# A change to a kernel

A Trainium2 kernel in raw Bass. Each change is traced through the code before it is run; then its result is given, and at the end why.

## The inputs

From the reference program:

~~~python
D_MODEL = 1024
BATCH = 1
SEQ = 256
DEPTH = 2
GRID_W = 64
HEAD_DIM = 64
Q_BLOCK = 128
EPS = 1e-6
A_Q_HEADS = 8
A_KV_HEADS = 2
ROPE_THETA = 10000.0
B_HEADS = 4
B_HEAD_DIM = 128
B_CHUNK = 128
C_HEADS = 8
NA_ROWS = 8
NA_COLS = 16
D_HEADS = 4
D_QK_DIM = 64
D_V_DIM = 2 * D_QK_DIM
T5_BUCKETS = 32
T5_MAX_DIST = 128
MEM_LEN = 256
CA_HEADS = 4
CA_HEAD_DIM = 128
D_FF = 2816
CONV_W = 3
EV_SIZES = (A_Q_HEADS * HEAD_DIM, A_KV_HEADS * HEAD_DIM, A_KV_HEADS * HEAD_DIM,
            B_HEADS * B_HEAD_DIM, B_HEADS * B_HEAD_DIM, B_HEADS * B_HEAD_DIM, B_HEADS * B_HEAD_DIM,
            4 * B_HEADS)
OD_SIZES = (C_HEADS * HEAD_DIM, C_HEADS * HEAD_DIM, C_HEADS * HEAD_DIM,
            2 * D_HEADS * D_QK_DIM, 2 * D_HEADS * D_QK_DIM, D_HEADS * D_V_DIM)
EV_MIX = A_Q_HEADS * HEAD_DIM + B_HEADS * B_HEAD_DIM
OD_MIX = C_HEADS * HEAD_DIM + D_HEADS * D_V_DIM
N_FOX = 6
N_DSA = 5
N_SB = 5
N_IDX_HEADS = 8
IDX_DIM = 64
TOPK_MAX = 256
N_MEM = 256
N_CA_HEADS = 4
def setup_inputs(seed=0):
    out = dict(first_inputs(seed))
    for name, value in second_inputs(seed + 1).items():
        if name != "x":
            out[name + "_2"] = value
    return out
def setup_inputs(seed=0):
    import zlib
    import numpy as np
    out = dict(_drawn_inputs(seed))
    spreads = {}
    factors = {'norm_cross': 8.0,
     'norm_mem': 6.152,
     'ev_attn_qk_gain': 8.0,
     'ev_mlstm_gain': 3.753,
     'od_na_qk_gain': 8.0,
     'od_na_rpb': 3.813,
     'od_diff_qk_gain': 3.853,
     'od_diff_gain': 4.887,
     'ca_qk_gain': 6.947,
     'ffn1_norm_2': 4.981,
     'mix_norm_2': 3.435,
     'b_fgate_2': 57.36,
     'ca_norm_2': 8.0,
     'mem_norm_2': 8.0,
     'ffn2_norm_2': 6.281,
     'final_norm_2': 7.987}
    for name, (base, spread) in spreads.items():
        noise = np.random.default_rng([zlib.crc32(name.encode()), seed]).standard_normal(out[name].shape)
        drawn = base * np.exp(spread * noise) if base else spread * noise
        out[name] = jnp.asarray(drawn.astype(out[name].dtype))
    for name, factor in factors.items():
        out[name] = (out[name] * factor).astype(out[name].dtype)
    return out
~~~

## The kernel

This version passes the check below. Parts that the changes do not touch are left out, as marked.

~~~python
import math
from contextlib import ExitStack
import numpy as np
import concourse.bass as bass
from concourse import mybir
F32 = mybir.dt.float32
F32R = mybir.dt.float32r
I32 = mybir.dt.int32
ALU = mybir.AluOpType
ACT = mybir.ActivationFunctionType
AX_X = mybir.AxisListType.X
P = 128
SEQ = 256
QT = SEQ // P
D = 1024
KT = D // P
HD = 64
# ... lines 18 to 21 left out
GRID_W = 64
NEG = -1e30
TAKEN = -3e38
EPS = 1e-6
# ... lines 26 to 29 left out
COLS = CHUNK // KT
DEPTH = 2
LOG_EXP = "natural_log_exp_and_others"
# ... lines 33 to 44 left out
    before = np.concatenate([(k < q)[:, t, 0:(t + 1) * P] for t in range(QT)], axis=1)
# ... lines 46 to 100 left out
    at, early, where = 0, 0, {}
# ... lines 102 to 107 left out
    rows, at = {}, 0
# ... lines 109 to 119 left out
def build(nc, io):
    ctx = ExitStack()
    with ctx:
# ... lines 123 to 127 left out
        prow, n_small, n_rows = param_rows()
# ... lines 129 to 132 left out
        X = [(sb(f"x{n}_hi", [P, KT, SEQ], F32R), sb(f"x{n}_lo", [P, KT, SEQ], F32R)) for n in range(2)]
        ft = sb("ft", [P, 23, SEQ])
        gt = sb("gt", [P, 24, SEQ])
        vt = sb("vt", [P, QT, D])
        wk = sb("wk", [P, 8, 512])
# ... lines 138 to 149 left out
        stat = sb("stat", [P, 4, 24])
# ... lines 151 to 157 left out
        squares = [wk[:, 4 + p, :] for p in range(4)]
# ... lines 159 to 166 left out
        mem_rs2, mem_rs = gt[:, 4, :], gt[:, 7, :]
        bank_pairs = [ctx.enter_context(nc.psum_tensor(f"banks{i}", [P, 2, 512], F32)) for i in range(4)]
        banks = [bank_pairs[i // 2][:, i % 2, :] for i in range(8)]
        lin_bank, post_bank = banks[4:6], banks[6:8]
# ... lines 171 to 180 left out
        def C(name, lo=0, n=None):
            at, w = where[name]
            return con[:, at + lo:at + (w if n is None else lo + n)]
# ... lines 184 to 201 left out
        names = ("x_loaded", "consts_loaded", "more_consts_loaded", "spread_loaded", "gains_loaded", "params_loaded", "mem_loaded",
# ... lines 203 to 206 left out
                 "weights_hi", "weights_split", "weights_split_pool", "parts_made", "merged", "parts_hi", "parts_ready", "xs_hi", "xs_ready", "x_added", "norm_ready",
                 "tok_norm", "tok_ready", "gated", "gate_scaled", "val_scaled", "qk_sq", "qk_sq_used", "qk_rs", "qk_rows",
                 "qk_spread", "qk_normed", "qk_rot", "qk_roped", "qk_rot_used", "gate_pre", "gate_ln", "gate_lf",
# ... lines 210 to 216 stand in the diff
        n_of = {}
        def number(kind, count=1):
            at = n_of.get(kind, 0)
            n_of[kind] = at + count
            return at
        set_chunks = []
        def chunk(n, pieces):
# ... lines 224 to 232 left out
        def mem_chunk(layer, buf, last_unit, pool=False):
# ... lines 234 to 245 left out
        def row_chunk(weights, col, n):
            v, at, pieces, tiles = slot_view(sum(len(b) for _, b in weights), n), 0, [], []
# ... lines 248 to 260 left out
        def feature_unit(c, w, buf, src0, tiles, col, n, post, dst=None, scale=1.0):
            return dict(chunk=c, post=post, dst=dst, scale=scale, n=n,
                        mms=[(slice(i * SEQ, (i + 1) * SEQ), [([v[a:b, k, col + i * P:col + (i + 1) * P] for v in w],
                                                               [x[a:b, src0 + j, :] for x in X[buf]]) for j, (k, a, b) in enumerate(tiles)])
                             for i in range(n)])
        def token_unit(c, w, buf, n, dsts, post="token"):
            return dict(chunk=c, post=post, dsts=dsts, n=n,
                        mms=[(slice(t * COLS, t * COLS + n), [([x[:, k, t * P:(t + 1) * P] for x in X[buf]], [v[:, k, 0:n] for v in w])
                                                              for k in range(KT)]) for t in range(QT)])
        FULL = [(k, 0, P) for k in range(KT)]
        def enroll(units):
            for un in units:
                un["u"] = number("lin")
                un["taker"], un["taken"] = ("lin_moved", number("plain") + 1) if un["post"] == "plain" else ("lin_free", number("taken") + 1)
                un["ffn"] = n_of.get("ffn", 0)
                un["gated"] = number("gated", 1 if un["post"] == "sigmoid" else 0) + 1
# ... lines 277 to 284 stand in the diff
            for _ in range(2):
                c += 1
                while c < len(chunks) and chunks[c]["mem"] is not None:
                    c += 1
            return c
# ... lines 290 to 295 left out
        def linear(units, norm=None, parts=None, then=None, **more):
            us = enroll(units)
            if then is not None:
                then["pairs"] = [(un["taker"], un["taken"]) for un in units]
            stage("linear", units=units, norm=norm, parts=parts, then=then, t0=number("tok", 1 if more.get("tokens") else 0), **more)
            return us
        def features(w, buf, c0, n, dst0, post="copy", scale=1.0, dst=ft):
            units = []
            for at in range(0, n, COLS):
                c, v = col_chunk(w, [(c0 + at, COLS)])
                tile = dst0 + at // P
                units.append(feature_unit(c, v, buf, 0, FULL, 0, 2, post, tile if dst is None else dst[:, tile:tile + 2, :], scale))
            return units
        def values(w, buf, c0, n, v0, post="token"):
            units = []
            for at in range(0, n, COLS):
                c, v = col_chunk(w, [(c0 + at, COLS)])
                units.append(token_unit(c, v, buf, COLS, [(0, COLS, vt[:, :, v0 + at:v0 + at + COLS], 1.0)], post))
            return units
        def residual_part(w, buf, half, part):
            c, v, tiles = half_chunk(w, half * 512, part * 512)
# ... lines 317 to 319 left out
        def memory_units(layer, buf, last_unit):
            c = mem_chunk(layer, buf, last_unit)
            wkv = io["ca_w_kv"][layer]
            us = enroll(features(wkv, buf, 0, 512, 0, "plain")) + enroll(values(wkv, buf, 512, 512, 0, "plain"))
# ... lines 324 to 327 left out
        def make_parts(src, n, buf, tile, made, per=1, by=None, scale=1.0):
# ... lines 329 to 339 left out
        def attention(kind, units, **more):
            dual = kind in ("mlstm", "difference")
            alone = all(len(un["heads"]) == 1 for un in units) if not dual else False
            stage("attention", att=kind, units=units, alone=alone, u0=number("att", len(units)), bufs=2, lag=2,
                  sc=[banks[i] for i in (0, 1, 6, 7)] if dual else bank_pairs[0], pt=[banks[2]] if dual else bank_pairs[1],
                  ob=[banks[3]] if dual else banks[6:8], **more)
# ... lines 346 to 355 left out
        def small_heads(buf, qtile, ktile, hs, v0, place, kv=None, bias=None, row=False, **more):
# ... lines 357 to 364 left out
        def large_head(buf, qtile, ktile, h):
            return dict(heads=[dict(q=ft[:, qtile + h, :], k=ft[:, ktile + h, :], pb=0, d=P, v=vt[:, :, h * P:(h + 1) * P], bias=None, row=None)],
                        at=(slice(0, P), slice(0, SEQ)), dst=tuple(x[:, h, :] for x in X[buf]))
# ... lines 368 to 399 left out
        def odd_mixer(norm, then):
# ... lines 401 to 417 left out
            heads_norm([(16 + h, 1, prow["od_diff_gain"] + h) for h in range(4)] + memory_keys(1), P, "rows_diff",
                       fill={"pre": (H[3] + 1, H[3]), 0: (H[3] + 1, H[3] + 1)})
            parts = make_parts(ft[:, 16:20, :], 4, o, 4, ("qk_normed", n_of["norm_group"] - 6))
# ... lines 421 to 428 stand in the diff
            units = features(wq, b, 0, 512, 0, scale=P ** -0.5)
            mem_chunk(layer, o, before)
            units += features(wkv, o, 0, 512, 4, "plain")
# ... lines 432 to 460 left out
        def hybrid_mixer(norm, then, l):
# ... lines 462 to 497 left out
            def gate(i):
                us = enroll(features(w, b, 3662 + i * COLS, COLS, 2 * i, "sigmoid", dst=gt))
# ... lines 500 to 527 left out
            linear(units, parts=parts_of_heads(n_of["att"] - 3), feeds=parts, join=True)
            return linear(features(io["w_out_2"][l], b, 0, D, 0, "residual", dst=None), parts=parts, then=then, join=True)[-1]
        stage("start", norm=(nm := fold(prow["norm_mix"], 0)))
# ... lines 531 to 537 stand in the diff
            nm, now = fold(prow["norm_mix"] + 8 * (l + 1) if l + 1 < DEPTH else prow["ffn1_norm_2"], 1 - b), nm
            ffn(now, nm, io["ffn_w_up"][l], io["ffn_w_down"][l], 1.0, l)
        for l in range(DEPTH):
            b = nm["buf"]
            nm, now = fold(prow["mix_norm_2"] + 8 * l, b), nm
            ffn(now, nm, io["ffn1_w_gu_2"][l], io["ffn1_w_down_2"][l], 0.5, None)
            nm, now = fold(prow["ca_norm_2"] + 8 * l, 1 - b), nm
            first_of_hybrid = len(chunks) if l == 0 else first_of_hybrid
            before = hybrid_mixer(now, nm, l)
            nm, now = fold(prow["ffn2_norm_2"] + 8 * l, b), nm
            cross_attention_2(now, nm, DEPTH + l, before, io["ca_w_q_2"][l], io["ca_w_kv_2"][l], io["ca_w_o_2"][l])
            now = nm
# ... lines 550 to 553 left out
        for i, st in enumerate(stages):
# ... lines 555 to 562 left out
        for st in stages:
# ... lines 564 to 634 left out
                        eng.tensor_scalar(mem_out[i][:, k, :], mem_x[:, k, :], cols[:, gain:gain + 1], None, ALU.mult).then_inc(S["mem_scaled"], 1)
# ... lines 636 to 685 left out
        def _(eng):
# ... lines 687 to 705 left out
            def sum_squares(nm):
                eng.wait_ge(S["sq_summed"], nm["n"] + 1)
# ... lines 708 to 714 stand in the diff
                    order.sort(key=lambda at_bank: (at_bank[0] + per == n, at_bank[1]))
                for k0, j in order:
                    bank, mms, chunk_of, before = pairs[j]
                    if j == 0:
                        eng.wait_ge(S[signal], at + (k0 + per) // tiles)
                    if nm is not None and k0 + per == n and j == 1:
                        sum_squares(nm)
# ... lines 722 to 731 stand in the diff
                            m = eng.matmul(bank[:, o], a[0], b[0], start=False, stop=k == n - 1, skip_group_check=True)
                    if k0 + per == n:
                        yield m
            emitted = [0]
            def bank_free(u):
                un = units_of[u]
                if u >= 2:
                    eng.wait_ge(S[units_of[u - 2]["taker"]], units_of[u - 2]["taken"])
                    if units_of[u - 2]["ffn"] != un["ffn"]:
                        eng.wait_ge(S["gate_scaled"], un["ffn"])
            def unit(u):
# ... lines 743 to 752 left out
                m.then_inc(S["lin_ready"], 1)
# ... lines 754 to 783 left out
            def mem_turn(which):
# ... lines 785 to 787 left out
                for b in (1, 2, 3, 0):
# ... lines 789 to 793 left out
                    m.then_inc(S["mem_turned"], 1)
            def mem_sums(which):
                eng.wait_ge(S["mem_summed"], which + 1)
# ... lines 797 to 799 left out
                m.then_inc(S["mem_ss"], 1)
            def linear(st):
                nm, parts, units = st["norm"], st["parts"], st["units"]
                for i, un in enumerate(units):
                    u = un["u"]
                    if i == 0 and (nm is not None or parts is not None):
                        signal, at, per, tiles = ("xs_ready", KT * nm["n"], 2, 1) if nm is not None else\
                            (parts["signal"], parts["h0"], parts["step"], parts["step"])
                        pairs = [(lin_bank[n["u"] % 2], n["mms"], n["chunk"], lambda u=n["u"]: bank_free(u)) for n in units[0:2]]
                        for m in as_it_comes(pairs, signal, at, per, nm, tiles, bool(st.get("first"))):
                            m.then_inc(S["lin_ready"], 1)
                        emitted[0] = u + 2
# ... lines 812 to 818 stand in the diff
                    if i >= 2 or (nm is None and parts is None):
# ... lines 820 to 824 left out
            def heads(st):
                gs, g0, r0 = st["groups"], st["g0"], st["r0"]
                per, R = P // st["d"], st["rows"]
# ... lines 828 to 861 left out
            def gates(st):
                eng.wait_ge(S["gate_lf"], st["n"] + 1)
                if st["cell"]:
# ... lines 865 to 877 left out
                    for d in range(2):
                        for q in range(QT):
                            o = (d * QT + q) * 4
                            first = q if d else 0
                            for t in range(first, QT):
                                f = lf[:, t, 8 * d + 4:8 * d + 8]
                                sums = C("strict", (t + q) * P, P) if d else C3("upto")[:, t, q * P:(q + 1) * P]
# ... lines 885 to 891 left out
            def attention(st):
                (dual if st["att"] in ("mlstm", "difference") else in_units)(st)
            def in_units(st):
                units, sc, pt, ob, u0 = st["units"], st["sc"], st["pt"], st["ob"], st["u0"]
# ... lines 896 to 907 stand in the diff
                    if qs is not None and i % 2 == 0:
                        eng.wait_ge(S["lin_free"], units_of[qs["units"][i // 2]]["taken"])
                    if i >= bufs:
# ... lines 911 to 913 left out
                        else:
                            eng.wait_ge(S["att_exp" if former["heads"][0]["bias"] is None else "att_max"], u0 + i - bufs + 1)
# ... lines 916 to 926 left out
                def turn(i):
# ... lines 928 to 943 left out
                def values(i):
                    u, un, j0 = u0 + i, units[i], i % bufs
                    eng.wait_ge(S["att_pts"], u + 1)
                    if i == 0 and st.get("values_in"):
                        eng.wait_ge(S[st["values_in"][0]], st["values_in"][1])
                    if i >= 2:
                        eng.wait_ge(S["att_done"], u - 1)
                    for k in range(QT):
                        for j, h in enumerate(un["heads"]):
                            q0 = k * P if un.get("causal") else 0
                            at = turned_at(un, q0 // P, k)
# ... lines 955 to 966 stand in the diff
                    if 0 <= i - 1 < len(units):
                        turn(i - 1)
            def dual(st):
# ... lines 970 to 975 left out
                def scores(i):
                    u, un = st["u0"] + i, units[i]
                    pair = sc[2 * (i % 2):2 * (i % 2) + 2]
                    if i >= bufs:
                        eng.wait_ge(S["att_prob"], u - bufs + 1)
                    if kind == "difference":
                        score(pair[0], un["q"][0:HD, :], un["k"][0:HD, :])
                        m = score(pair[1], un["q"][HD:P, :], un["k"][HD:P, :])
                    else:
                        score(pair[0], un["q"], un["k"])
                        m = eng.matmul(pair[1][:, :], pick[0:HD, un["h"]:un["h"] + 1].to_broadcast([HD, P]), rr[0:HD, :], start=True, stop=True)
                    m.then_inc(S["att_scores"], 1)
                def turn(i):
                    u = st["u0"] + i
                    eng.wait_ge(S["att_prob"], u + 1)
                    if i:
                        eng.wait_ge(S["att_pts"], u)
                    for t in range(QT):
                        for k in range(QT):
                            at = turned_at(units[i], t, k)
                            m = eng.transpose(pt[0][:, at:at + P], probs[i % bufs][:, t, k * P:(k + 1) * P], ident)
                    m.then_inc(S["att_pt"], 1)
                def values(i):
                    u, un = st["u0"] + i, units[i]
                    eng.wait_ge(S["att_pts"], u + 1)
                    if i:
                        eng.wait_ge(S["att_done"], u)
                    for k in range(QT):
                        m = eng.matmul(ob[0][:, 0:SEQ], un["v"][:, k, :], probsT_flat[i % 2][:, k * SEQ:(k + 1) * SEQ], start=k == 0, stop=k == QT - 1)
                    m.then_inc(S["att_o"], 1)
# ... lines 1006 to 1024 left out
            def ffn(st):
                steps, s0, gate = st["steps"], st["s0"], st["gate"]
                def mms(j, part):
                    w = steps[j][part][1]
                    return [(slice(i * SEQ, (i + 1) * SEQ), [([v[:, k, i * P:(i + 1) * P] for v in w], [x[:, k, :] for x in X[st["norm"]["buf"]]])
                                                            for k in range(KT)]) for i in range(2)]
                def up(j):
                    if j >= 2:
# ... lines 1033 to 1039 stand in the diff
                                 (post_bank[0], mms(0, "val"), steps[0]["val"][0], lambda: None)]
                        for m, signal in zip(as_it_comes(pairs, "xs_ready", KT * st["norm"]["n"], 2, st["norm"]), ("ffn_gate", "ffn_up")):
                            m.then_inc(S[signal], 1)
                        return
                    for part, bank, signal in (("gate", gate[j % 2], "ffn_gate"), ("val", post_bank[j % 2], "ffn_up")):
# ... lines 1045 to 1047 left out
                        m.then_inc(S[signal], 1)
# ... lines 1049 to 1082 left out
        def _(eng):
            steps = [0]
            def step(ins):
                steps[0] += 1
                return ins.then_inc(S["act_step"], 1)
            def hold():
                eng.wait_ge(S["act_step"], steps[0])
# ... lines 1090 to 1096 left out
            def split_upto(c):
                while rounded[0] <= min(c, len(chunks) - 1):
                    i = rounded[0]
                    rounded[0] += 1
                    ch = chunks[i]
                    eng.wait_ge(loaded[i % SLOTS], ch["loaded"])
                    if ch["mem"] is not None:
                        eng.wait_ge(S["lin_ready"], ch["last"] + 1)
                        eng.activation(X[ch["mem"]][0][:, :, :], raw[i % SLOTS][:, :].rearrange("p (k c) -> p k c", c=SEQ), ACT.Copy)\
                           .then_inc(S["weights_hi"], 1)
                        continue
                    s = ch["set"]
                    if s >= SETS:
                        name, value = chunks[set_chunks[s - SETS]]["release"]
                        eng.wait_ge(S[name], value)
                    eng.activation(whi[s % SETS][:, 0:ch["n"]], raw[i % SLOTS][:, 0:ch["n"]], ACT.Copy).then_inc(S["weights_hi"], 1)
            moved = [0]
            def evac_upto(end):
                while moved[0] < end:
                    u = moved[0]
                    un = units_of[u]
                    moved[0] += 1
                    if un["post"] != "plain":
                        continue
                    eng.wait_ge(S["lin_ready"], u + 1)
                    if "dsts" in un:
                        (a, b, dst, _), = un["dsts"]
                        src = lin_bank[u % 2][:, :].rearrange("p (t c) -> p t c", t=QT)[:, :, a:b]
                    else:
                        dst, src = un["dst"], lin_bank[u % 2][:, 0:un["n"] * SEQ].rearrange("p (n c) -> p n c", c=SEQ)
                    eng.activation(dst, src, ACT.Copy).then_inc(S["lin_moved"], 1)
# ... lines 1128 to 1132 left out
            def flush(end):
                while gated[0] < end:
                    un = units_of[gated[0]]
                    gated[0] += 1
                    if un["post"] == "sigmoid":
                        eng.wait_ge(S["lin_free"], un["taken"])
                        eng.activation(un["dst"], un["dst"], ACT.Tanh, scale=0.5).then_inc(S["gated"], 1)
            def norm_pair(nm, p):
                signal, value = nm["pairs"][p]
                eng.wait_ge(S[signal], value)
                two = xT[:, 2 * p:2 * p + 2, :]
                for k in (2 * p, 2 * p + 1):
                    eng.activation(X[nm["buf"]][0][:, k, :], xT[:, k, :], ACT.Identity, scale=cols[:, nm["gain"] + k:nm["gain"] + k + 1],
                                   bias=C("zero")).then_inc(S["xs_hi"], 1)
                eng.activation(squares[p].rearrange("p (k c) -> p k c", c=SEQ), two, ACT.Square).then_inc(S["sq_ready"], 1)
            def roots_of(total, y, y2, done):
                step(eng.activation(y, total, ACT.Ln, scale=1.0 / D, bias=C("eps")))
                hold()
                step(eng.activation(y, y, ACT.Exp, scale=-0.5))
                hold()
# ... lines 1153 to 1159 stand in the diff
                eng.dma_start(prm[0:16, 0, :], io["norm_mix"].rearrange("l (r c) -> (l r) c", c=P)).then_inc(S["gains_loaded"], 16)
                eng.wait_ge(S["cols_turned"], 1)
# ... lines 1162 to 1175 left out
            def mem_turned(which):
                for i, b in enumerate((1, 2, 3, 0)):
                    eng.wait_ge(S["mem_turned"], 4 * which + i + 1)
                    eng.activation(mem_x[:, 2 * b:2 * b + 2, :], banks[b][:, :].rearrange("p (n c) -> p n c", c=SEQ), ACT.Copy).then_inc(S["mem_copied"], 1)
                eng.wait_ge(S["mem_copied"], 4 * which + 4)
                eng.activation(mem_sq, mem_x, ACT.Square).then_inc(S["mem_squared"], 1)
            def mem_roots(which):
                eng.preload_act_table_set(LOG_EXP)
                eng.wait_ge(S["mem_ss"], which + 1)
                roots_of(post_bank[0][:, 0:SEQ], mem_rs, mem_rs2, S["mem_rs"])
            def sines():
                eng.wait_ge(S["angle_ready"], 1)
                eng.activation(sinp, wk[:, 2, 0:SEQ], ACT.Sin)
                eng.activation(cosp, wk[:, 2, SEQ:], ACT.Sin).then_inc(S["sines_made"], 1)
# ... lines 1190 to 1195 left out
                    eng.activation(X[parts["buf"]][0][:, parts["tile"] + k, :], parts["src"][:, k, :], ACT.Copy, scale=parts["scale"])\
# ... lines 1197 to 1252 left out
            def norms_of_heads(st):
# ... lines 1254 to 1265 left out
                eng.activation(rstd2[0:R, 0, 0:SEQ], y, ACT.Square).then_inc(S["qk_rs"], 1)
            def gate_logs(st):
# ... lines 1268 to 1274 left out
                eng.activation(gate_abs[:, :, 0:w], gate_abs[:, :, 0:w], ACT.Ln, bias=C("one")).then_inc(S["gate_ln"], 1)
# ... lines 1276 to 1283 left out
            def attention(st):
                (dual if st["att"] in ("mlstm", "difference") else in_units)(st)
            def in_units(st):
                units, sc, pt, u0 = st["units"], st["sc"], st["pt"], st["u0"]
# ... lines 1288 to 1300 stand in the diff
                    eng.activation(stat[:, pair, 20:24], y, ACT.Square).then_inc(S["q_rs"], 1)
# ... lines 1302 to 1314 left out
                def logs(i):
# ... lines 1316 to 1328 left out
                    eng.activation(t, t, ACT.Ln, bias=C("one")).then_inc(S["att_exp"], 1)
# ... lines 1330 to 1340 left out
                    eng.activation(pair_probsT[:, j0:j0 + m, 0:n], pt[:, j0:j0 + m, 0:n], ACT.Copy).then_inc(S["att_pts"], 1)
# ... lines 1342 to 1351 stand in the diff
                    if i < len(units):
                        (logs if sticks(i) else exps)(i)
# ... lines 1354 to 1361 stand in the diff
                units, kind, bufs, lag, pt = st["units"], st["att"], st["bufs"], st["lag"], st["pt"]
# ... lines 1363 to 1453 left out
        def _(eng):
            steps = [0]
            def step(ins):
                steps[0] += 1
                return ins.then_inc(S["dve_step"], 1)
            def hold():
                eng.wait_ge(S["dve_step"], steps[0])
# ... lines 1461 to 1470 left out
            def split_upto(c):
# ... lines 1472 to 1487 left out
            def evac_upto(end):
                while evacuated[0] < end:
                    evacuated[0] += 1
                    evac(evacuated[0] - 1)
            def evac(u):
                un, bank = units_of[u], lin_bank[u % 2]
                if un["post"] == "plain":
                    return
                eng.wait_ge(S["lin_ready"], u + 1)
                if un["post"] == "token":
                    for a, b, dst, scale in un["dsts"]:
                        for t in range(QT):
                            m = eng.tensor_scalar(dst[:, t, :], bank[:, t * COLS + a:t * COLS + b], rstd_tok[:, t:t + 1], scale, ALU.mult, ALU.mult)
# ... lines 1501 to 1507 stand in the diff
                                             op0=ALU.mult, op1=ALU.mult).then_inc(S["lin_free"], 1)
                elif un["post"] == "residual":
                    x = xT[:, un["dst"]:un["dst"] + 2, :]
                    eng.tensor_tensor(x, tiles, x, ALU.add).then_inc(S["lin_free"], 1)
                else:
# ... lines 1513 to 1515 left out
                    eng.scalar_tensor_tensor(out=g, in0=g, scalar=1.0, in1=tiles, op0=ALU.add, op1=ALU.mult).then_inc(S["lin_free"], 1)
                    if b:
                        eng.wait_ge(S["lin_free"], un["taken"])
# ... lines 1519 to 1521 left out
                        else:
                            eng.tensor_tensor(acc, acc, g, ALU.add).then_inc(S["merged"], 1)
# ... lines 1524 to 1530 left out
            def norm_lo(nm, p):
                hi, lo = X[nm["buf"]]
                for k in (2 * p, 2 * p + 1):
                    eng.wait_ge(S["xs_hi"], KT * nm["n"] + k + 1)
                    eng.scalar_tensor_tensor(out=lo[:, k, :], in0=xT[:, k, :], scalar=cols[:, nm["gain"] + k:nm["gain"] + k + 1],
                                             in1=hi[:, k, :].bitcast(F32), op0=ALU.mult, op1=ALU.subtract).then_inc(S["xs_ready"], 1)
                if p:
                    eng.wait_ge(S["sq_ready"], 4 * nm["n"] + p + 1)
                    hold()
                    total = eng.tensor_tensor(squares[0], squares[0], squares[p], ALU.add)
                    if p < 3:
                        step(total)
                    else:
                        total.then_inc(S["sq_summed"], 1)
            def newton(y, y2, total, d_eps, half, done, scale=None):
                step(eng.scalar_tensor_tensor(out=y2, in0=total, scalar=d_eps, in1=y2, op0=ALU.add, op1=ALU.mult))
                hold()
                step(eng.tensor_scalar(y2, y2, -half, 1.5, ALU.mult, ALU.add))
                hold()
                if scale is None:
                    eng.tensor_tensor(y, y, y2, ALU.mult).then_inc(done, 1)
# ... lines 1552 to 1560 stand in the diff
                eng.tensor_copy(rr[:, :], C("zero").to_broadcast([P, 512]))
                eng.tensor_copy(ident_r[:, :], ident)
# ... lines 1563 to 1595 left out
                eng.tensor_tensor(flat[:, 0:512], flat[:, 0:512], flat[:, 512:1024], ALU.add).then_inc(S["mem_summed"], 1)
# ... lines 1597 to 1634 left out
            def rotate(rope, j):
# ... lines 1636 to 1646 left out
                eng.tensor_tensor(x, x, by_sin, ALU.add).then_inc(S["qk_rot_used"], 1)
            def linear(st):
                nm, parts, then, units, mem = st["norm"], st["parts"], st["then"], st["units"], st.get("mem")
                feeds, rope, gates = st.get("feeds"), st.get("rope"), st.get("gates")
# ... lines 1651 to 1658 stand in the diff
                        norm_roots(nm)
                    if i == 2 and st.get("tokens"):
# ... lines 1661 to 1666 left out
                    if gates and i == gates["at"]:
                        eng.wait_ge(S["lin_free"], gates["unit"]["taken"])
# ... lines 1669 to 1693 left out
            def heads(st):
# ... lines 1695 to 1697 left out
                R = st["rows"]
# ... lines 1699 to 1726 left out
            def gate_inputs(st):
# ... lines 1728 to 1730 left out
                eng.tensor_tensor(z, z, st["bias"].unsqueeze(1).to_broadcast([P, QT, w]), ALU.add).then_inc(S["gate_pre"], 1)
# ... lines 1732 to 1738 left out
            def attention(st):
                (dual if st["att"] in ("mlstm", "difference") else in_units)(st)
            def negated(out, x, bias, low, most=3e38):
                return eng.tensor_tensor_reduce(out=out, in0=x, in1=bias, scale=-1.0, scalar=most, op0=ALU.add, op1=ALU.min, accum_out=low)
            def in_units(st):
                units, sc, ob, u0 = st["units"], st["sc"], st["ob"], st["u0"]
                top, qs = units[0].get("top_k"), st.get("queries")
                bufs = 2 if st["alone"] else 1
                ahead = 2 if st["alone"] and units[0]["heads"][0]["bias"] is None else 0
                def maxima(i):
# ... lines 1749 to 1752 left out
                    if heads[0]["bias"] is None:
# ... lines 1754 to 1756 left out
                            return
                        step(low)
# ... lines 1759 to 1765 stand in the diff
                        return
                    if i >= 2:
# ... lines 1768 to 1773 left out
                def normalise(i):
                    u, b, un = u0 + i, i % 2, units[i]
                    m = len(un["heads"])
                    eng.wait_ge(S["att_exp"], u + 1)
                    step(eng.reciprocal(stat[:, 2 * b:2 * b + m, 12:14], stat[:, 2 * b:2 * b + m, 4:6]))
                    hold()
                    for j in range(m):
                        for t in range(QT):
                            p = pair_probs[b][:, j, t * SEQ:t * SEQ + keys(un, t)]
                            ins = eng.tensor_scalar(p, p, stat[:, 2 * b + j, 12 + t:13 + t], None, ALU.mult)
                    ins.then_inc(S["att_prob"], 1)
# ... lines 1785 to 1794 left out
                            step(eng.tensor_tensor_scan(tmp[:, j, part][:, ::-1], C("one").to_broadcast([P, keys(units[i], t)]), soft[:, j, part][:, ::-1],
                                                        0.0, ALU.mult, ALU.add))
                    hold()
                    eng.tensor_tensor(z, z, tmp, ALU.subtract).then_inc(S["att_max"], 1)
                def output(i):
                    u, un = u0 + i, units[i]
                    rows, columns = un["at"]
                    eng.wait_ge(S["att_o"], u + 1)
                    out, (hi, lo) = ob[i % 2][rows, columns], un["dst"]
# ... lines 1804 to 1809 stand in the diff
                    step(eng.tensor_tensor(n, n, C("na_window").unsqueeze(1).to_broadcast([P, 16, SEQ]), ALU.add))
# ... lines 1811 to 1838 left out
            def dual(st):
                units, kind, bufs, lag = st["units"], st["att"], st["bufs"], st["lag"]
                sc, ob = st["sc"], st["ob"]
                def bank(b, s):
# ... lines 1843 to 1892 left out
                def output(i):
                    eng.wait_ge(S["att_o"], st["u0"] + i + 1)
                    eng.tensor_copy(units[i]["dst"], ob[0][:, 0:SEQ]).then_inc(S["att_done"], 1)
# ... lines 1896 to 2048 left out
~~~

## The check

Each version is built for the chip and then run in the instruction-level simulator with its race detector on. The run must end, and the outputs must be finite and agree with the reference within bounds. A version can fail by a data race, a semaphore race, a deadlock, NaN or inf, wrong values, a read of memory that it has not written, or a refusal by the build. The simulator fills memory that was never written with NaN and refuses most reads of bytes that still belong to an earlier tile.

## Change 1, to the kernel above

~~~diff
--- before.py
+++ after.py
@@ -210,7 +210,7 @@
                  "gate_rows", "att_scores", "att_max", "att_exp", "att_prob", "att_pt", "att_pts", "att_o",
                  "att_done", "att_z", "rows_hi", "rows_ready", "idx_scores", "idx_relu", "idx_acc", "ffn_gate", "ffn_up", "ffn_conv0", "ffn_conv",
                  "ffn_tanh", "ffn_act", "ffn_down", "ffn_out", "angle_ready", "sines_made", "lam_dots", "lam_exp",
-                 "q_sq", "q_sums", "q_rs", "q_scaled", "mem_turned", "mem_copied", "mem_squared", "mem_summed", "mem_ss", "mem_rs", "mem_scale", "mem_scaled", "mem_stored")
+                 "q_sq", "q_sums", "q_total", "q_rs", "q_scaled", "mem_turned", "mem_copied", "mem_squared", "mem_summed", "mem_ss", "mem_rs", "mem_scale", "mem_scaled", "mem_stored")
         S = {n: sem(n) for n in names}
         stages, chunks, units_of = [], [], []
         on_pool = [False]
@@ -277,8 +277,8 @@
                 chunks[un["chunk"]]["release"] = ("lin_ready", un["u"] + 1)
                 units_of.append(un)
             return [un["u"] for un in units]
-        def fold(gain_row, buf):
-            return dict(gain=gain_row, buf=buf, n=number("fold"))
+        def fold(gain_row, buf, roots=True):
+            return dict(gain=gain_row, buf=buf, n=number("fold"), r=number("roots", 1 if roots else 0))
         def stage(kind, join=False, fill=None, **f):
             stages.append(dict(kind=kind, join=join, fill=fill or {}, late=on_pool[0], **f))
         def two_on(c):
@@ -421,8 +421,8 @@
             return linear(residual_half(wo, o, 1), parts=parts, then=then, join=True)[-1]
         def cross_attention(norm, then, wq, wo):
             b = norm["buf"]
-            us = linear(features(wq, b, 0, 512, 4), norm=norm, join=True, queries=True)
-            attention("softmax", [large_head(b, 4, 0, h) for h in range(4)], join=True, queries=dict(units=us, n=number("queries", 2), tile=4))
+            us = enroll(features(wq, b, 0, 512, 4, "query"))
+            attention("softmax", [large_head(b, 4, 0, h) for h in range(4)], join=True, queries=dict(units=us, norm=norm, n=number("queries", 2)))
             linear(residual_half(wo, b, 0), parts=parts_of_heads(n_of["att"] - 4), then=then, join=True)
         def cross_attention_2(norm, then, layer, before, wq, wkv, wo):
             b, o = norm["buf"], 1 - norm["buf"]
@@ -531,7 +531,7 @@
         nm["pairs"] = [("x_copied", p + 1) for p in range(4)]
         for l in range(DEPTH):
             b = nm["buf"]
-            nm, now = fold(prow["norm_cross"] + 8 * l, b), nm
+            nm, now = fold(prow["norm_cross"] + 8 * l, b, roots=False), nm
             (even_mixer if l % 2 == 0 else odd_mixer)(now, nm)
             nm, now = fold(prow["norm_ffn"] + 8 * l, 1 - b), nm
             cross_attention(now, nm, io["ca_w_q"][l], io["ca_w_o"][l])
@@ -708,7 +708,7 @@
                 for i in range(2):
                     m = eng.matmul(post_bank[1][:, 0:SEQ], C("add128"), squares[0][:, i * SEQ:(i + 1) * SEQ], start=i == 0, stop=i == 1)
                 m.then_inc(S["ss_ready"], 1)
-            def as_it_comes(pairs, signal, at, per, nm=None, tiles=1, in_turn=False):
+            def as_it_comes(pairs, signal, at, per, nm=None, tiles=1, in_turn=False, between=None):
                 n = len(pairs[0][1][0][1])
                 order = [(k0, j) for k0 in range(0, n, per) for j in range(len(pairs))]
                 if in_turn:
@@ -722,10 +722,18 @@
                     if k0 == 0:
                         arrived(chunk_of)
                         before()
-                    for i, (o, operands) in enumerate(mms):
+                    hooked = between is not None and k0 + per == n and j == 1
+                    for i, (o, operands) in enumerate(mms if hooked else ()):
                         for k in range(k0, k0 + per):
                             a, b = operands[k]
-                            eng.matmul(bank[:, o], a[1], b[0], start=i == 0 and k == 0, stop=False, skip_group_check=True)
+                            eng.matmul(bank[:, o], a[1], b[0], start=False, stop=False, skip_group_check=True)
+                            eng.matmul(bank[:, o], a[0], b[1], start=False, stop=False, skip_group_check=True)
+                    if hooked:
+                        between()
+                    for i, (o, operands) in enumerate(mms):
+                        for k in range(0 if hooked else per):
+                            a, b = operands[k0 + k]
+                            eng.matmul(bank[:, o], a[1], b[0], start=i == 0 and k0 + k == 0, stop=False, skip_group_check=True)
                             eng.matmul(bank[:, o], a[0], b[1], start=False, stop=False, skip_group_check=True)
                         for k in range(n if k0 + per == n else 0):
                             a, b = operands[n - 1 - k]
@@ -812,7 +820,7 @@
                         if st.get("first"):
                             start_rest()
                     if i == 2 and st.get("tokens"):
-                        eng.wait_ge(S["norm_ready"], nm["n"] + 1)
+                        eng.wait_ge(S["norm_ready"], nm["r"] + 1)
                         for t in range(QT):
                             m = eng.matmul(post_bank[1][:, SEQ + t:SEQ + t + 1], nrs[0:1, t * P:(t + 1) * P], C("one")[0:1, :], start=True, stop=True)
                         m.then_inc(S["tok_norm"], 1)
@@ -896,12 +904,20 @@
                 qs = st.get("queries")
                 bufs = 2 if st["alone"] else 1
                 def query_sums(pair):
+                    un = units_of[qs["units"][pair]]
+                    sums = lin_bank[un["u"] % 2]
+                    eng.wait_ge(S["lin_free"], un["taken"])
+                    if pair == 0:
+                        eng.wait_ge(S["sq_summed"], qs["norm"]["n"] + 1)
+                        for t in range(QT):
+                            for i in range(2):
+                                at = i * SEQ + t * P
+                                eng.matmul(sums[:, 4 + t:5 + t], squares[0][:, at:at + P], C("one"), start=i == 0, stop=i == 1)
                     eng.wait_ge(S["q_sq"], qs["n"] + pair + 1)
                     for j in range(2):
                         for t in range(QT):
                             at = 2 * j + t
-                            m = eng.matmul(lin_bank[qs["units"][pair] % 2][:, at:at + 1], wk[:, 2 + pair, j * SEQ + t * P:j * SEQ + (t + 1) * P], C("one"),
-                                           start=True, stop=True)
+                            m = eng.matmul(sums[:, at:at + 1], wk[:, 2 + pair, j * SEQ + t * P:j * SEQ + (t + 1) * P], C("one"), start=True, stop=True)
                     m.then_inc(S["q_sums"], 1)
                 def scores(i):
                     un, j0, stick = units[i], i % bufs, units[i].get("stick") is not None
@@ -955,12 +971,33 @@
                             m = eng.matmul(ob[i % 2][h["pb"]:h["pb"] + h["d"], q0:SEQ], h["v"][:, k, :],
                                            pair_probsT[:, j0 + j, at:at + SEQ - q0], start=k == 0, stop=k == QT - 1, skip_group_check=True)
                     m.then_inc(S["att_o"], 1)
+                def from_queries():
+                    def first_scores():
+                        query_sums(0)
+                        scores(0)
+                        scores(1)
+                    asked = [units_of[u] for u in qs["units"]]
+                    pairs = [(lin_bank[un["u"] % 2], un["mms"], un["chunk"], lambda u=un["u"]: bank_free(u)) for un in asked]
+                    for m in as_it_comes(pairs, "xs_ready", KT * qs["norm"]["n"], 2, in_turn=True, between=first_scores):
+                        m.then_inc(S["lin_ready"], 1)
+                    emitted[0] = asked[-1]["u"] + 1
+                    turn(0)
+                    query_sums(1)
+                    scores(2)
+                    scores(3)
+                    turn(1)
+                    values(0)
+                    values(1)
+                    turn(2)
+                    turn(3)
+                    values(2)
+                    values(3)
+                if qs is not None:
+                    from_queries()
+                    return
                 for i in range(len(units) + 2):
                     if i < len(units):
                         scores(i)
-                    if qs is not None and i == 1:
-                        query_sums(0)
-                        query_sums(1)
                     fill(st, i)
                     if i >= 2:
                         values(i - 2)
@@ -1033,7 +1070,7 @@
                         eng.wait_ge(S["gate_scaled"], s0 + j - 1)
                         eng.wait_ge(S["val_scaled"], s0 + j - 1)
                     if j == 1:
-                        eng.wait_ge(S["norm_ready"], st["norm"]["n"] + 1)
+                        eng.wait_ge(S["norm_ready"], st["norm"]["r"] + 1)
                         eng.wait_ge(S[st["last"][1]["taker"]], st["last"][1]["taken"])
                     if j == 0:
                         pairs = [(gate[0], mms(0, "gate"), steps[0]["gate"][0], lambda: eng.wait_ge(S[st["last"][0]["taker"]], st["last"][0]["taken"])),
@@ -1153,7 +1190,7 @@
                 eng.activation(y2, y, ACT.Square).then_inc(done, 1)
             def norm_roots(nm):
                 eng.preload_act_table_set(LOG_EXP)
-                eng.wait_ge(S["ss_ready"], nm["n"] + 1)
+                eng.wait_ge(S["ss_ready"], nm["r"] + 1)
                 roots_of(post_bank[1][:, 0:SEQ], nrs[:, :], nrs2, S["rs_ready"])
             def start(st):
                 eng.dma_start(con[:, 0:n_early], io["consts"][:, 0:n_early]).then_inc(S["consts_loaded"], 16)
@@ -1288,13 +1325,13 @@
                 qs = st.get("queries")
                 bufs = 2 if st["alone"] else 1
                 def query_squares(pair):
-                    at = qs["tile"] + 2 * pair
-                    eng.wait_ge(S["lin_free"], units_of[qs["units"][pair]]["taken"])
-                    eng.activation(wk[:, 2 + pair, :].rearrange("p (n c) -> p n c", c=SEQ), ft[:, at:at + 2, :], ACT.Square).then_inc(S["q_sq"], 1)
+                    u = qs["units"][pair]
+                    eng.wait_ge(S["lin_ready"], u + 1)
+                    eng.activation(wk[:, 2 + pair, :], lin_bank[u % 2], ACT.Square).then_inc(S["q_sq"], 1)
                 def query_roots(pair):
                     y = stat[:, pair, 16:20]
-                    eng.wait_ge(S["q_sums"], qs["n"] + pair + 1)
-                    step(eng.activation(y, lin_bank[qs["units"][pair] % 2][:, 0:4], ACT.Ln, bias=C("eps128")))
+                    eng.wait_ge(S["q_total"], qs["n"] + pair + 1)
+                    step(eng.activation(y, stat[:, 2 + pair, 16:20], ACT.Ln, bias=C("zero")))
                     hold()
                     step(eng.activation(y, y, ACT.Exp, scale=-0.5))
                     hold()
@@ -1342,10 +1379,11 @@
                 def sticks(i):
                     return 0 <= i < len(units) and units[i].get("stick") is not None
                 if qs is not None:
+                    split_upto(two_on(units_of[qs["units"][0]]["chunk"]))
+                    eng.preload_act_table_set(LOG_EXP)
                     query_squares(0)
-                    query_squares(1)
+                    split_upto(two_on(units_of[qs["units"][1]]["chunk"]))
                     query_roots(0)
-                    query_roots(1)
                 for i in range(len(units) + 2):
                     if sticks(i) and not sticks(i - 1):
                         eng.preload_act_table_set(LOG_EXP)
@@ -1354,8 +1392,12 @@
                     if sticks(i - 1):
                         stick_probs(i - 1)
                     fill(st, i)
+                    if qs is not None and i == 0:
+                        query_squares(1)
                     if 0 <= i - 1 < len(units):
                         back(i - 1)
+                    if qs is not None and i == 1:
+                        query_roots(1)
                     if i in st.get("tanh", {}):
                         flush(st["tanh"][i])
             def dual(st):
@@ -1501,7 +1543,9 @@
                     m.then_inc(S["lin_free"], 1)
                     return
                 tiles = bank[:, 0:un["n"] * SEQ].rearrange("p (n c) -> p n c", c=SEQ)
-                if un["post"] in ("copy", "sigmoid"):
+                if un["post"] == "query":
+                    eng.tensor_copy(un["dst"], tiles).then_inc(S["lin_free"], 1)
+                elif un["post"] in ("copy", "sigmoid"):
                     if un.get("after"):
                         eng.wait_ge(S[un["after"][0]], un["after"][1])
                     eng.scalar_tensor_tensor(out=un["dst"], in0=tiles, scalar=un["scale"], in1=nrs[:, :].unsqueeze(1).to_broadcast([P, un["n"], SEQ]),
@@ -1552,9 +1596,9 @@
                 else:
                     eng.scalar_tensor_tensor(out=y, in0=y, scalar=scale, in1=y2, op0=ALU.mult, op1=ALU.mult).then_inc(done, 1)
             def norm_roots(nm):
-                eng.wait_ge(S["rs_ready"], nm["n"] + 1)
+                eng.wait_ge(S["rs_ready"], nm["r"] + 1)
                 newton(nrs[:, :], nrs2, post_bank[1][:, 0:SEQ], D * EPS, 0.5 / D, S["norm_ready"])
-                eng.wait_ge(S["norm_ready"], nm["n"] + 1)
+                eng.wait_ge(S["norm_ready"], nm["r"] + 1)
             def start(st):
                 eng.memset(rpt, 0.0).then_inc(S["rpt_zeroed"], 1)
                 eng.wait_ge(S["consts_loaded"], 16)
@@ -1651,8 +1695,7 @@
                 if parts is not None and parts["count"] == 4:
                     parts_lo(parts, 0, 4)
                 for i, un in enumerate(units):
-                    if i == 0 or not st.get("queries"):
-                        split_upto(two_on(un["chunk"]))
+                    split_upto(two_on(un["chunk"]))
                     if i == 0 and st.get("first"):
                         tables_by_distance()
                     if i == 0 and nm is not None:
@@ -1759,7 +1802,7 @@
                         pair = i // 2
                         if i % 2 == 0:
                             eng.wait_ge(S["q_rs"], qs["n"] + pair + 1)
-                            newton(stat[:, pair, 16:20], stat[:, pair, 20:24], lin_bank[qs["units"][pair] % 2][:, 0:4], P * EPS, 0.5, S["q_scaled"])
+                            newton(stat[:, pair, 16:20], stat[:, pair, 20:24], stat[:, 2 + pair, 16:20], 0.0, 0.5, S["q_scaled"])
                             eng.wait_ge(S["q_scaled"], qs["n"] + pair + 1)
                         hold()
                         eng.tensor_tensor(neg, neg, stat[:, pair:pair + 1, 16 + 2 * b:18 + 2 * b], ALU.mult).then_inc(S["att_max"], 1)
@@ -1804,6 +1847,36 @@
                     step(eng.tensor_copy(hi, out))
                     hold()
                     eng.tensor_tensor(lo, out, hi.bitcast(F32), ALU.subtract).then_inc(S["att_done"], 1)
+                def query_totals(pair):
+                    sums = lin_bank[qs["units"][pair] % 2]
+                    eng.wait_ge(S["q_sums"], qs["n"] + pair + 1)
+                    if pair == 0:
+                        step(eng.tensor_scalar(stat[:, 2, 20:20 + QT], sums[:, 4:4 + QT], P * EPS / D, P * EPS * EPS, ALU.mult, ALU.add))
+                        hold()
+                    eng.tensor_tensor(stat[:, 2 + pair, 16:20].rearrange("p (j t) -> p j t", t=QT), sums[:, 0:4].rearrange("p (j t) -> p j t", t=QT),
+                                      stat[:, 2, 20:20 + QT].unsqueeze(1).to_broadcast([P, 2, QT]), ALU.add).then_inc(S["q_total"], 1)
+                def from_queries():
+                    first, second = qs["units"]
+                    split_upto(two_on(units_of[first]["chunk"]))
+                    evac_upto(first + 1)
+                    query_totals(0)
+                    maxima(0)
+                    maxima(1)
+                    normalise(0)
+                    evac_upto(second + 1)
+                    query_totals(1)
+                    normalise(1)
+                    maxima(2)
+                    maxima(3)
+                    normalise(2)
+                    output(0)
+                    normalise(3)
+                    output(1)
+                    output(2)
+                    output(3)
+                if qs is not None:
+                    from_queries()
+                    return
                 if units[0].get("tables"):
                     eng.wait_ge(S["bias_loaded"], 16 * BIAS_DMAS)
                     n = na_bias.rearrange("p h t k -> p (h t) k")
~~~

### Trace

1. Hunks in order.
- `q_total`: one more semaphore.
- `fold(..., roots=True)`: adds `r`, a separate count of folds that take roots.
- `cross_attention`: the query `linear` stage becomes `enroll(...)` with post `"query"`. The attention stage carries `norm`.
- `norm_cross` fold: `roots=False`.
- `as_it_comes`: a `between` hook in the last trip of the second pair.
- PE token and ffn waits on `norm_ready`: `n` becomes `r`.
- PE `query_sums` and `from_queries`: `lin_bank` columns 0:6, with `squares[0]` and `wk[:, 2 + pair]` as operands.
- ACT `norm_roots`: `r`. ACT `query_squares`: now reads `lin_bank` itself. ACT `query_roots`: reads `stat[:, 2 + pair, 16:20]`. The order of ACT calls changes.
- DVE `evac`: a plain copy for `"query"`. DVE `norm_roots`: `r`. DVE linear split: always. Newton input: `stat`. `query_totals` and `from_queries`: new.

2. Fold counts. Does any waiter now count an increment that never comes? A fold with `roots=False` takes `number("roots", 0)`, so the next true fold gets the same `r` that the skipped one saw. The printed waits on `ss_ready`, `rs_ready` and `norm_ready` use `r`. `sq_summed`, `sq_ready` and `xs_ready` still use `n`; their producers are `norm_pair` and `norm_lo`, and all folds still produce them. The DVE linear stage calls `norm_roots(nm)` right under `if i == 0 and nm is not None:`. Splits of the folded x are therefore not visibly tied to that removed branch; the lines that call `norm_pair` and `norm_lo` are left out.

3. The arithmetic. The old q was r·q with r = 1/sqrt(ss/D + EPS), then normalised by sum(q²r²) + P·EPS. Multiplying through by 1/r² gives sum(q²) + P·EPS/D·ss + P·EPS². `query_totals` forms `P * EPS / D` times the sum plus `P * EPS * EPS`, so the two agree. Newton then uses 0.0 as its added epsilon on that total, which also agrees.

4. `as_it_comes` with `in_turn=True`, n = 8, per = 2. The order is (0,0),(2,0),(4,0),(0,1),(2,1),(4,1),(6,0),(6,1). The waits for j = 0 reach `at + 6` before j = 1 starts, and `at + 8` before (6,0). At (6,0) the generator yields and `lin_ready` is attached before it resumes. At (6,1) `hooked` is true: low products for k = 6, 7 are issued, then `between()`, then `range(0)` trips, then eight hi·hi products per tile. Every product appears once. `start=True` was issued at (0,1) only. `between()` writes the first unit's bank and score banks, not the second unit's bank, so its `start=True` cannot clear the open group's bits. The sums are complete.

5. Legality of new operands. `squares[0][:, at:at + P]` with `C("one")` gives a [128,1] output, the form that the query sums already use. `stat` is [P,4,24]: rows 2 and 3 columns 16:20, and row 2 columns 20:22, are inside it. Newton writes rows 0 and 1 columns 16:24, so these are disjoint. Each total has one PSUM input (`sums`) and one SBUF input, which the Trainium skill's PSUM page permits. `stat[:, 2, 20:22]` is written at pair 0 and `hold()` follows; pair 1 reads it later.

6. Deadlock, in order of the engines. PE: (6,0) raises `lin_ready` of the first unit. ACT `query_squares(0)` and DVE `evac_upto(first + 1)` follow, giving `q_sq` and `lin_free`. PE then passes `query_sums(0)`, scores 0 and 1 and the second `lin_ready`. DVE `query_totals(0)` raises `q_total`, ACT `query_roots(0)` raises `q_rs`, DVE maxima 0 releases exps 0. `normalise(0)` precedes `evac_upto(second + 1)`; it needs only exps(0). PE `turn(0)` needs `att_prob` 1, then `query_sums(1)` needs the second evacuation and ACT `query_squares(1)`, issued after exps(0). ACT back(0) needs `turn(0)`, and `query_roots(1)` needs `query_totals(1)`. No cycle appears.
The tail: PE values(0) and values(1) precede turn(2). DVE normalise(2) and output(0) precede normalise(3). values(2) needs `att_done` of unit 0, which output(0) gives. This closes too.

7. `lin_bank` of the first unit, pair 0. Who touches it after `lin_ready`? DVE reads all 512 columns in `eng.tensor_copy(un["dst"], tiles).then_inc(S["lin_free"], 1)`. ACT reads all 512 columns in `eng.activation(wk[:, 2 + pair, :], lin_bank[u % 2], ACT.Square).then_inc(S["q_sq"], 1)`. Both wait only for `lin_ready`.
PE then does `eng.wait_ge(S["lin_free"], un["taken"])`, and for pair 0 `eng.wait_ge(S["sq_summed"], ...)`, and issues `eng.matmul(sums[:, 4 + t:5 + t], squares[0]...)` for t = 0, 1. Only after those four matmuls comes `eng.wait_ge(S["q_sq"], qs["n"] + pair + 1)`.
Columns 4 and 5 are thus overwritten with no wait on ACT's Square, which reads those columns.

8. Could another wait supply the order? `lin_free` is raised by DVE's copy, and the `"query"` branch waits on no ACT increment after `lin_ready`. DVE's preceding `split_upto(two_on(first))` can only depend on ACT rounding, issued before `query_squares(0)`. `sq_summed` comes from DVE adding earlier squares, long before. PE's `lin_ready` says nothing about its readers. No path from the end of Square(0) to the matmuls on columns 4:6 exists. In the old code Square read `ft`, and the bank had only the DVE reader, so `lin_free` was enough; the change added a reader without moving the first write behind `q_sq`.
In time the DVE copy (about 120 + 512 cycles at 0.96 GHz) may outlast the Square (about 172 + 512 at 1.2 GHz), so PE's matmuls on columns 4:6 could still come after Square's read if both start together. That is timing, not order; ACT also has a table preload and a rounding pass ahead of it, which may make it late.

9. The same pair of reads: ACT Square and DVE copy read one bank and all quadrants with nothing between them. The Trainium skill's PSUM page counts ACT and DVE reads of one bank and quadrant as a collision. For pair 1, Square(1) and `evac_upto(second + 1)` are equally unordered, though PE there waits for both `lin_free` and `q_sq` before writing. Whether the simulator reports read against read is not shown.

10. Weighing. Arithmetic, counts, matmul coverage and deadlock order close on the printed lines. The write of `sums[:, 4:6]` beside ACT's Square is unordered on every schedule, and the ACT/DVE bank reads add a second conflict. The forecast is a data race in the first cross attention, with a pass possible only if the detector judges by actual overlap.

Verdict before the run: it fails with a data race (chance of passing: 17 in 100).

### Result

The version failed with a data race.

~~~text
PsumBankConflict: PSUM bank conflict (core 0): Activation READ(banks2) and the earlier DVE READ(banks2) both use PSUM bank 4, partitions 0-31, and nothing orders them: the earlier instruction is DVE instruction #262 and engine Activation is only synchronized with DVE instructions through #259.
Prior Instruction I-22323 : DVE TensorCopy wait:S[lin_ready]>=25 out=[dt.float32@ft_set+1024:[[5888, 128], [1, 512]]] in=[dt.float32@banks2_set:[[1024, 128], [1, 512]]]  update:S[lin_free]++1
Current Instruction I-19669 : ACT Activation wait:S[lin_ready]>=25 out=[dt.float32@wk_set+1024:[[4096, 128], [1, 512]]] in=[dt.float32@banks2_set:[[1024, 128], [1, 512]], 0, 1, 0] func=ActivationFunctionType.Square  update:S[q_sq]++1
~~~

## Trying a fix

Steps 7 to 9 found this fault. I-22323, DVE's `tensor_copy`, and I-19669, ACT's Square, both wait only for `lin_ready` 25 and read bank 4; ACT is synchronized only through DVE #259. Square must follow the copy, and PE's writes to columns 4 and 5 must follow Square.

~~~diff
--- before.py
+++ after.py
@@ -908,4 +908,5 @@
                     sums = lin_bank[un["u"] % 2]
                     eng.wait_ge(S["lin_free"], un["taken"])
+                    eng.wait_ge(S["q_sq"], qs["n"] + pair + 1)
                     if pair == 0:
                         eng.wait_ge(S["sq_summed"], qs["norm"]["n"] + 1)
@@ -914,5 +915,4 @@
                                 at = i * SEQ + t * P
                                 eng.matmul(sums[:, 4 + t:5 + t], squares[0][:, at:at + P], C("one"), start=i == 0, stop=i == 1)
-                    eng.wait_ge(S["q_sq"], qs["n"] + pair + 1)
                     for j in range(2):
                         for t in range(QT):
@@ -1327,5 +1327,5 @@
                 def query_squares(pair):
                     u = qs["units"][pair]
-                    eng.wait_ge(S["lin_ready"], u + 1)
+                    eng.wait_ge(S["lin_free"], units_of[u]["taken"])
                     eng.activation(wk[:, 2 + pair, :], lin_bank[u % 2], ACT.Square).then_inc(S["q_sq"], 1)
                 def query_roots(pair):
~~~

Each pair now runs DVE copy, ACT Square, PE sums, DVE totals. `evac_upto(second + 1)` needs only `exps(0)`, which ACT issues before `query_squares(1)`, so the added `lin_free` wait closes no cycle. No count or space total changes. The remaining risk is a second fault behind this first report, in left-out waits of `scores`, `exps` or `maxima`, or in the regrouped sums; a pass is more likely than not. Chance of passing: 70 in 100.

The patched version passed the check.

The run confirms the order copy, Square, sums in the simulator; no chip ran it. The patch cures the fault: Square still reads the bank, as the change intended. It gives up the overlap of Square with the copy and, at pair 0, with the four column 4:6 matmuls. The `q_sq` hunk was not tested alone. The forecast's "needs only `exps(0)`" is false: `evac` also waits for the second unit's `lin_ready`.

## Why change 1 failed

The rule comes from the message and the Trainium skill's PSUM page: two engines on one bank and quadrant need an order, even when both only read. Before the change, Square read `ft` after waiting on `lin_free`, so DVE alone read the projection in the bank. A chip would be harmed if the reads overlap: the page reports `PSUM_COLLISION` and mostly wrong data for an ACT read against a DVE read.

The trace in hindsight. The forecast before the first run was right. Step 9 named the pair the message reports; step 10 put it second, behind PE's write of columns 4:6. No run shows that write reported; the patched version orders it too, by taking the `q_sq` wait before those matmuls.

False in step 8: "the bank had only the DVE reader". The old `query_roots` on ACT also read `[:, 0:4]`, after `q_sums`; only the projection itself had DVE as sole reader.

The result settles step 9's doubt: read against read is reported. Steps 2 and 6 rested partly on left-out lines (`norm_pair` callers, `exps`, `maxima`).

To carry over. When a change moves an engine's input from an SBUF copy back to the PSUM bank from which another engine makes the copy, check that a semaphore orders this read against the copying engine's read where the two share a quadrant of the bank, since reads by two engines also conflict.
